# A change to a kernel

A Trainium2 kernel in raw Bass. Each change is traced through the code before it is run; then its result is given, and at the end why.

## The inputs

From the reference program:

~~~python
D_MODEL = 2048
BATCH = 1
SEQ = 256
DEPTH = 2
NORM_EPS = 1e-6
BLOCK = 128
LRU_WIDTH = 1024
LRU_BLOCKS = 8
LRU_BLOCK_DIM = LRU_WIDTH // LRU_BLOCKS
CONV_WIDTH = 4
LRU_C = 8.0
SWA_Q_HEADS = 16
SWA_KV_HEADS = 2
SWA_HEAD_DIM = 64
SWA_GROUP = SWA_Q_HEADS // SWA_KV_HEADS
SWA_WIDTH = SWA_Q_HEADS * SWA_HEAD_DIM
SWA_KV_WIDTH = SWA_KV_HEADS * SWA_HEAD_DIM
WINDOW = 128
EVEN_SPLITS = [LRU_WIDTH, LRU_WIDTH, SWA_WIDTH, SWA_KV_WIDTH, SWA_KV_WIDTH, SWA_WIDTH]
EVEN_IN = sum(EVEN_SPLITS)
EVEN_MIX = LRU_WIDTH + SWA_WIDTH
MLA_HEADS = 8
MLA_Q_RANK = 768
MLA_KV_RANK = 512
MLA_NOPE = 128
MLA_ROPE = 64
MLA_V = 128
MLA_WIDTH = MLA_HEADS * MLA_V
ROPE_THETA = 10000.0
DIFF_HEADS = 8
DIFF_QK = 64
DIFF_V = 2 * DIFF_QK
DIFF_QK_WIDTH = DIFF_HEADS * 2 * DIFF_QK
DIFF_WIDTH = DIFF_HEADS * DIFF_V
DIFF_LAYER_IDX = 1
DIFF_LAMBDA_INIT = 0.8 - 0.6 * math.exp(-0.3 * DIFF_LAYER_IDX)
ODD_IN = sum(ODD_SPLITS)
ODD_MIX = MLA_WIDTH + DIFF_WIDTH
GRID_W = 64
CTX_LEN = 256
def setup_inputs(seed=0):
    out = dict(first_inputs(seed))
    for name, value in second_inputs(seed + 1).items():
        if name != "x":
            out[name + "_2"] = value
    return out
def setup_inputs(seed=0):
    import zlib
    import numpy as np
    out = dict(_drawn_inputs(seed))
    spreads = {}
    factors = {'l0_gate_x_b': 8.0,
     'l0_gate_a_b': 8.0,
     'l0_sinks': 6.919,
     'l1_q_norm': 8.0,
     'l1_kv_norm': 8.0,
     'l1_lambda_q2': 4.414,
     'l1_lambda_k2': 3.03,
     'l1_subln': 4.736,
     'norm_w_2': 4.799,
     'final_norm_w_2': 2.816}
    for name, (base, spread) in spreads.items():
        noise = np.random.default_rng([zlib.crc32(name.encode()), seed]).standard_normal(out[name].shape)
        drawn = base * np.exp(spread * noise) if base else spread * noise
        out[name] = __import__('jax').numpy.asarray(drawn.astype(out[name].dtype))
    for name, factor in factors.items():
        out[name] = (out[name] * factor).astype(out[name].dtype)
    return out
~~~

## The kernel

This version passes the check below. Parts that the changes do not touch are left out, as marked.

~~~python
from contextlib import ExitStack
import numpy as np
import concourse.bass as bass
from concourse import mybir
F32 = mybir.dt.float32
F32R = mybir.dt.float32r
ALU = mybir.AluOpType
ACT = mybir.ActivationFunctionType
AX = mybir.AxisListType.X
ds = bass.ds
P = 128
T = 256
TT = T // P
H = T // 2 + 1
D = 2048
KT = D // P
# ... lines 17 to 23 stand in the diff
C_V = C_K + SWA_KV
C_G = C_V + SWA_KV
# ... lines 26 to 40 left out
COUNT = {s: n for s, n, _ in STAGES}
PIECES = {s: p for s, _, p in STAGES}
BANKS = {"diff": (0, 1, 2, 3), "mla": (2, 3, 0, 4, 1), "ret": (0, 2, 1, 3, 4), "conv": (0, 1, 2, 3)}
BANKS = {s: BANKS.get(s, (0, 1)) for s, _, _ in STAGES}
PAIRS = {"lru": ((0, 1), (2, 3)), "swa": ((2, 3), (0, 1)), "cq": ((2, 3), (0, 1)), "four": ((2, 3), (0, 1)),
# ... lines 46 to 49 left out
for _s, _n, _p in STAGES:
# ... lines 51 to 53 left out
ADA_RING, ADA_N, ADA_K = 4, 512, D // P
_units = [("lru", 2, (4, 5, 5)), ("lru", 3, (4, 5, 5))] + [("swa", i, (1, 5, 6)) for i in range(4)]
_units += [("out0", i, range(8)) for i in (1, 2, 3)]
# ... lines 57 to 71 stand in the diff
LOOPS = {s: [(i, i + 1) for i in range(COUNT[s])] for s in ("lru", "swa", "out0", "cq", "diff", "mla", "out1", "four",
                                                                "out2", "out3")}
# ... lines 74 to 76 left out
ADA_B, G_Q, G_KV, G_SUB, C_X = (1, 0), (1, 96), (1, 102), (1, 106), (1, 107)
CONV3_W, C_CTX, G_FIN = (2, 0), (2, 96), (2, 112)
def constants():
# ... lines 80 to 84 left out
    before = np.where(j > i, 0.0, NEG).astype(f)
# ... lines 86 to 99 left out
    cos64, sin64 = tables((pos[None, :] * freq[:, None]).astype(f))
    rot = rotation(32)
    rot[64:, 64:] = rot[:64, :64]
    first = np.concatenate([ident, band, full, np.concatenate([cos64, cos64], 0),
                            np.concatenate([sin64, sin64], 0), rot], 1)
    inv = (f(10000.0) ** (-np.arange(32, dtype=f) / f(32))).astype(f)
    row = (np.arange(T) // 64).astype(f)
# ... lines 107 to 125 left out
    return np.ascontiguousarray(first, dtype=f), np.ascontiguousarray(second, dtype=f)
def build(nc, d, out, stop_after=None):
    ctx = ExitStack()
    with ctx:
        phase = [ctx]
        def sb(name, shape, dt=F32):
            return phase[0].enter_context(nc.sbuf_tensor(name, shape, dt))
        sems = {}
# ... lines 134 to 142 stand in the diff
        yt = y[:, :].rearrange("p (k n) -> p k n", n=T)
        pc = sb("param_cols", [P, 3, P])
        ident = sb("ident", [P, P])
# ... lines 146 to 152 stand in the diff
        sinks = sb("sinks", [P, 16])
        nlam = sb("neg_lambda", [P, 2])
        stat = sb("stat", [P, 4, 2 * TT])
# ... lines 156 to 159 left out
        cq_stat = sb("latent_stat", [P, 5, 2 * TT])
        dif_stat = sb("diff_stat", [P, 3, 2 * TT])
        pa = ExitStack()
# ... lines 163 to 175 stand in the diff
        act2 = sb("act2_hl", [P, KT, 2 * T], F32R)
        const_b = sb("const_b", [P, 3588])
        fno = sb("fno", [P, 2, T])
        scr_b = sb("scr_b", [P, 4608])
        ret_stat = sb("ret_stat", [P, 3, TT])
        acc_x2 = sb("acc_x2", [P, ADA_N])
# ... lines 182 to 185 left out
        cos64 = const_a[:, 768:1024]
        sin64 = const_a[:, 1024:1280]
        rot64 = const_a[:, 1280:1408]
# ... lines 189 to 200 left out
        prow = y[:, 0:3 * P].rearrange("p (t n) -> p t n", t=3)
        zt = y[:, 16 * T:16 * T + TT * CQ_COLS].rearrange("p (t n) -> p t n", t=TT)
# ... lines 203 to 208 stand in the diff
        weighted = y[:, 4 * T:8 * T].rearrange("p (t n) -> p t n", t=TT)
        PS = ctx.enter_context(nc.psum_tensor("banks", [P, 8, 512], F32))
        def bank(n):
            return PS[:, n, :]
        def half_of(b, n):
            return PS[:, b, n * T:(n + 1) * T]
# ... lines 215 to 223 left out
        s_w = [sem(f"weights_landed{k}") for k in range(RING)]
        s_hi = sem("piece_hi")
        s_lo = sem("piece_lo")
        s_used = sem("piece_used")
        s_full = sem("proj_banks_full")
# ... lines 229 to 235 stand in the diff
        s_cb = sem("const_b_landed")
        s_ctx = sem("ctx_landed")
# ... lines 238 to 249 left out
        s_stw = sem("state_weights")
        s_n = {k: sem(f"norm_{k}") for k in ("sum", "mean", "root", "diag", "rows", "rows_sb", "psum", "tile", "hi", "lo")}
# ... lines 252 to 260 left out
        s_gbias = sem("gate_bias_landed")
        S = {}
        for stage, names in {
            "lru": ("conv", "gates", "gate", "tanh", "sig", "y"),
            "swa": ("keys", "gate", "scores", "max", "exp", "prob", "probT", "probT_sb", "o", "y"),
            "cq": ("squares", "mean", "root", "scaled", "turned", "hi", "lo", "rope_raw", "rot"),
            "diff": ("keys", "gate", "scores", "max", "exp", "prob", "probT", "probT_sb", "o", "sq", "mean", "root", "tok", "tokT", "y"),
            "mla": ("gate", "rot", "rope", "scores", "max", "exp", "prob", "probT", "probT_sb", "o", "y"),
# ... lines 269 to 276 left out
        last = order if stop_after is None else order[:order.index(stop_after) + 1]
# ... lines 278 to 303 left out
        NORM_BANKS = {0: 0, 1: 8, 3: 16, 4: 24, 5: 32}
# ... lines 305 to 307 left out
            return 2 + n % 4 if k == 0 else 4 + n % 3
        def ada_steps(stage, first, i, p):
# ... lines 310 to 316 stand in the diff
                return [(ADA_K * (ADA_FOUR + n) + q, q) for q in steps.get(p, ())]
            if stage == "conv" and 1 <= first < 5:
                return [(ADA_K * (i - 1 + ADA_CONV) + q, q) for q in SIXTEENTHS.get(p, ())]
            return []
# ... lines 321 to 338 stand in the diff
        GROUPS["out2"] = GROUPS["out3"] = [(2 * q, 2) for q in range(8)] + [(KT + f, n) for f, n in FOURS]
        MIX0 = {"out0": 0, "out1": 4, "out2": 9, "out3": 21}
# ... lines 341 to 347 left out
        def _(sp):
            def x_chunk(c):
                part = slice(512 * c, 512 * c + 512)
                sp.dma_start(x[:, :, part], d["x"][0].rearrange("(t p) n -> p t n", p=P)[:, :, part]).then_inc(s_x[c], 16)
            def row_load(ap, tile, first, n):
                sp.dma_start(prow[first:first + n, tile, :], ap).then_inc(s_par[1 + min(tile, 1)], 16)
# ... lines 354 to 430 left out
            def load_ada(stage, i, a, k):
# ... lines 432 to 445 stand in the diff
                        g = PIECE0[stage] + PIECES[stage] * i + p
                        pieces = sources(stage, i, p)
# ... lines 448 to 454 stand in the diff
                            parameter_rows(p - 3)
                        for a, k in ada_steps(stage, first, i, p):
                            if stage == "ret" and first == 0 and k == 0:
                                sp.wait_ge(s_n["psum"], NORM_BANKS[3] + 8)
                            if stage == "four" and first == 1 and k == 0:
                                sp.wait_ge(S["ret"]["o"], COUNT["ret"])
# ... lines 461 to 464 left out
            if stop_after is None:
                for n, (first, end) in enumerate(STORES):
                    sp.wait_ge(s_first, n + 1)
                    sp.dma_start(out[0, 0:P, first:end], x[:, 0, first:end]).then_inc(s_out, 16)
                for n, (first, end) in enumerate(QUARTERS[:2]):
                    sp.wait_ge(s_second, n + 1)
                    sp.dma_start(out[0, P:T, first:end], x[:, 1, first:end]).then_inc(s_out, 16)
                sp.wait_ge(s_out, 16 * (len(STORES) + len(QUARTERS)))
# ... lines 473 to 482 left out
        lru_xc, lru_g, lru_gi, lru_gr, lru_r, lru_u, lru_sg = (
            scr_a[:, 518 + 512 * n:1030 + 512 * n] for n in range(7))
        gate_w = scr_a[:, 4102:4614].rearrange("p (b w n) -> p b w n", b=2, w=2)
# ... lines 486 to 491 stand in the diff
        dif_sq, dif_tok = view(scr_a[:, 2560:3072], 4, P), view(scr_a[:, 3072:3584], TT, T)
        CQ_PARTS = {0: [(0, 512, 0)], 1: [(0, 256, 1), (256, 512, 2)], 2: [(0, 256, 3)]}
        mla_s, mla_t = scr_a[:, 2048:2816], scr_a[:, 2816:3584]
        mla_qr0, mla_qr = scr_a[:, 3584:3840], scr_a[:, 4096:4352]
        ret_qk, ret_tmp, _, _, ret_kc, ret_vc, ret_S, ret_D, ret_xi = (
# ... lines 497 to 505 left out
        gate_rows = scr_b[:, 2560:4608]
# ... lines 507 to 515 left out
        def pcol(which, n, width=1):
            tile, first = which
            return pc[:, tile, ds(first + n, width)]
# ... lines 519 to 559 left out
        def _(pool):
            nc.gpsimd.memset(y[:, 0:3 * P], 0.0)
            nc.gpsimd.memset(ones[:, :], 1.0).then_inc(s_set, 1)
            pool.wait_ge(s_used, 2)
            pool.dma_start(sinks[:, :], d["l0_sinks"].partition_broadcast(P)).then_inc(s_misc, 16)
            pool.dma_start(lg[:, :], d["ret_decay_logit_2"].rearrange("o a h -> (o a h)").partition_broadcast(P))\
                .then_inc(s_misc, 16)
            for n, name in enumerate(("l1_lambda_q1", "l1_lambda_k1", "l1_lambda_q2", "l1_lambda_k2")):
                pool.dma_start(lam_rows[:, n, :], d[name].partition_broadcast(P)).then_inc(s_misc, 16)
            gx = d["l0_gate_x_w"].rearrange("b k n -> k b n")
            ga = d["l0_gate_a_w"].rearrange("b k n -> k b n")
            def gates(i):
                pool.dma_start(gate_w[:, :, 0, :], gx[:, ds(2 * i, 2), :]).then_inc(s_gw, 16)
# ... lines 573 to 578 stand in the diff
            if wanted("ret"):
                pool.wait_ge(S["cq"]["lo"], 4)
                for n in range(CTX_PARTS):
                    pool.wait_ge(s_used, pieces_before("diff", 1) + 4 * n)
                    t, part = n // 4, slice(512 * (n % 4), 512 * (n % 4) + 512)
                    pool.dma_start(ctx_sb[:, t, part], d["ctx_2"][0, t * P:(t + 1) * P, part]).then_inc(s_ctx, 16)
                pool.wait_ge(s_yl, MIX0["out1"] + len(GROUPS["out1"]))
# ... lines 586 to 591 stand in the diff
                pool.wait_ge(s_cb, 16)
# ... lines 593 to 595 left out
                pool.dma_start(gate_rows, d["ada_b_2"][0, 2 * D:3 * D].partition_broadcast(P)).then_inc(s_gbias, 16)
# ... lines 597 to 602 left out
            if wanted("conv"):
                pool.wait_ge(s_n["lo"], NORM_BANKS[5] + 8)
                pool.dma_start(gate_rows, d["ada_b_2"][1, 2 * D:3 * D].partition_broadcast(P)).then_inc(s_gbias, 16)
            if wanted("out3"):
                pool.wait_ge(s_yl, MIX0["out3"] + len(GROUPS["out3"]))
                pool.dma_start(gain_bc, d["final_norm_w_2"].partition_broadcast(P)).then_inc(s_gain, 16)
        @block.scalar
        def _(sc):
            def split(stage):
                def run(i, hook, first=0):
                    for p in range(PIECES[stage]):
                        g = pieces_before(stage, i) + p
                        landed(sc, stage, i, p)
# ... lines 616 to 622 stand in the diff
            def copy(dst, src, **k):
                return nc.scalar.activation(dst, src, ACT.Copy, **k)
# ... lines 625 to 630 left out
            def turned_high(k, n):
                pair, b = TURN_ORDER[k][n], turned_bank(k, n)
                gains = G_L0 if k == 0 else G_L1
                sc.wait_ge(s_n["psum"], NORM_BANKS[k] + n + 1)
# ... lines 635 to 754 left out
            def cq(p, i):
# ... lines 756 to 759 left out
                for t in range(TT):
                    full(sc, "cq", i, 1 + t)
                    z, r = pair_bank("cq", i, t), stat[:, 3, t:t + 1]
                    for first, end, row in CQ_PARTS[i]:
                        nc.scalar.activation(y[:, 512 * t + first:512 * t + end], z[:, first:end], ACT.Square, scale=r,
                                             accum_out=cq_stat[:, row, t:t + 1])
# ... lines 766 to 771 left out
            def cq_end(p, i=2):
# ... lines 773 to 779 left out
                def highs(tiles):
                    for kt in tiles:
                        last = copy(cn[:, kt, 0:T], latent_half(kt), scale=latent_gain(kt))
                    last.then_inc(s["hi"], 1)
# ... lines 784 to 786 left out
                if p == 8:
# ... lines 788 to 794 stand in the diff
                if p == 2:
                    sc.wait_ge(s["y"], i + 1)
                    full(sc, "diff", i, 1)
                    copy(at_q, bank(A), scale=64 ** -0.5).then_inc(s_free, 1)
                    full(sc, "diff", i, 2)
                    copy(at_k, bank(B)).then_inc(s_free, 1)
                    full(sc, "diff", i, 3)
                    copy(at_v[:, 0:T], half_of(C, 0), scale=stat[:, 3, 0:1])
                    nc.scalar.activation(at_g[:, 0:T], half_of(C, 1), ACT.Silu, scale=stat[:, 3, 0:1]).then_inc(s_free, 1)
# ... lines 804 to 806 left out
                    copy(at_v[:, T:2 * T], half_of(3, 0), scale=stat[:, 3, 1:2]).then_inc(s_free, 1)
# ... lines 808 to 815 left out
                if p == 12:
                    sc.wait_ge(s["o"], i + 1)
                    o = view(bank(6), 4, P)
                    for n in range(4):
                        last = nc.scalar.activation(dif_sq[:, n, :], o[:, n, :], ACT.Square,
                                                    accum_out=dif_stat[:, 0, n:n + 1])
# ... lines 822 to 929 left out
            def decay_ready():
# ... lines 931 to 938 stand in the diff
                        **{p: [lambda p=p: norm_hi(k, dst, (p + 1,), bias)] for p in (3, 4, 5, 6)}}
            def after_out(k, sums, bias):
                return norm_steps([root_table, sums, lambda: norm_root(k)], k, act, bias)
            def shift(cols, first):
                return lambda f: cols[:, first + f:first + f + 1]
# ... lines 944 to 948 left out
            def context_scale(t):
                if t == 0:
                    sc.wait_ge(s_croot, 1)
                return copy(ctx_sb[:, t, :], ctx_sb[:, t, :], scale=stat[:, 3, t:t + 1])
            def context_tile(b):
# ... lines 954 to 961 stand in the diff
                                                scale=modc[:, 0, f:f + 1], bias=ada_c[:, f:f + 1])
                last.then_inc(s_n["tile"], 1)
                nc.scalar.drain()
                copy(act2[:, 2 * b:2 * b + 2, 0:T], tmp).then_inc(s_n["hi"], 1)
            def weighted_squares(i, t):
                return nc.scalar.activation(weighted[:, t, :], weighted[:, t, :], ACT.Square,
                                            accum_out=parts[:, TT + t, ds(i, 1)])
# ... lines 969 to 973 left out
            def second_block():
# ... lines 975 to 977 left out
                for t in range(TT):
                    sc.wait_ge(s_free, bank_count("out1", n, t + 1))
                    nc.scalar.activation(junk[:, 512 * t:512 * t + 512], x[:, t, ds(out_cols(n), 512)], ACT.Square,
                                         accum_out=parts[:, t, n:n + 1])
# ... lines 982 to 985 left out
            def decay_to_end():
                sc.wait_ge(s_dec, 1)
                nc.scalar.activation(state_w[:, :, :], state_w[:, :, :], ACT.Exp).then_inc(s_stw, 1)
            def step(post, n, i):
                return lambda: post(n, i)
# ... lines 991 to 1044 left out
            if wanted("out1"):
                n = COUNT["mla"] - 1
                post1, _ = out_sums("out1")
                def out1_and_context(p, i):
# ... lines 1049 to 1061 left out
                    at = {(1, 6): 0, (1, 7): 1, (2, 0): 2, (2, 1): 3, (2, 2): 4, (2, 3): 5, (2, 4): 6, (2, 6): 7}
                    if (i, p) in at:
                        context_tile(at[i, p])
                stage_loop(sc, "out1", split("out1"), out1_and_context, placed({
# ... lines 1066 to 1068 left out
                    3: [step(mla, 4, n)],
                    5: [step(mla, 6, n)],
# ... lines 1071 to 1077 stand in the diff
                    if p == 5:
                        sc.wait_ge(S["ret"]["y"], COUNT["ret"] + 1)
# ... lines 1080 to 1100 left out
            if wanted("out3"):
# ... lines 1102 to 1111 left out
                for t in range(TT):
                    sc.wait_ge(s_added, COUNT["out2"] + n + t + 2)
                    nc.scalar.activation(junk[:, 512 * t:512 * t + 512], x[:, t, ds(out_cols(n), 512)], ACT.Square,
                                         accum_out=parts[:, t, n:n + 1]).then_inc(s_n["sum"], 1)
# ... lines 1116 to 1118 left out
                    if t == 0:
                        for first, end in STORES:
                            copy(x[:, 0, first:end], gained[:, 0, first:end], scale=stat[:, 3, 0:1]).then_inc(s_first, 1)
                        nc.scalar.drain()
                for q, (first, end) in enumerate(QUARTERS[2:]):
                    copy(x[:, 1, first:end], gained[:, 1, first:end], scale=stat[:, 3, 1:2]).then_inc(s_third, 1)
# ... lines 1125 to 1128 left out
        def _(ve):
            drain = nc.vector.drain
# ... lines 1131 to 1179 stand in the diff
                total, mean, near, r = (stat[:, row, 0:n] for row in range(4))
# ... lines 1181 to 1184 left out
                if k == 4:
# ... lines 1186 to 1189 left out
                    stt(mean[:, TT:], mean[:, 0:TT], EPS, mean[:, TT:], ALU.mult, ALU.add).then_inc(s_n["mean"], 1)
                else:
                    ts(mean, total, 1.0 / D, EPS, ALU.mult, ALU.add).then_inc(s_n["mean"], 1)
# ... lines 1193 to 1265 left out
            def norm_steps(first, *args):
                return {2: [first], 3: [lambda: normed(*args, (4,))], 4: [lambda: normed(*args, (5,))],
                        5: [lambda: normed(*args, (6,))], 6: [lambda: normed(*args, (7,)), drain]}
# ... lines 1269 to 1394 left out
            def cq_end(p, i=2):
# ... lines 1396 to 1415 left out
                def lows(group, tiles):
                    ve.wait_ge(s["hi"], group)
# ... lines 1418 to 1420 left out
                    last.then_inc(s["lo"], 1)
# ... lines 1422 to 1427 left out
                if p == 13:
# ... lines 1429 to 1435 stand in the diff
                s = S["diff"]
                if p == 2:
                    drain()
                    ve.wait_ge(s_free, bank_count("diff", i, 2))
# ... lines 1440 to 1455 left out
                if p == 13:
# ... lines 1457 to 1460 left out
                    for t in range(TT):
                        for h in range(2):
                            at = slice(h * P, (h + 1) * P)
# ... lines 1464 to 1593 left out
                ve.sem_inc(S["conv"][name], 1)
            def none(p, i):
                pass
            def step(post, n, i):
                return lambda: post(n, i)
# ... lines 1599 to 1695 left out
                add_by_tile("out2")
# ... lines 1697 to 1793 left out
                split("conv")(0, placed(norm_steps(last_block, *norm5)))
# ... lines 1795 to 1797 left out
            if wanted("out3"):
# ... lines 1799 to 1811 left out
                for t in range(TT):
# ... lines 1813 to 1820 left out
                    ts(mean, parts[:, t, n:n + 1], 1.0 / D, stat[:, 0, t:t + 1], ALU.mult, ALU.add).then_inc(s_n["mean"], 1)
# ... lines 1822 to 1830 left out
                for first, end in QUARTERS[:2]:
                    ts(x[:, 1, first:end], gained[:, 1, first:end], stat[:, 3, 1:2], None, ALU.mult).then_inc(s_second, 1)
        @block.tensor
        def _(te):
# ... lines 1835 to 1841 stand in the diff
                    r = mm(out, hi, a[:, kt, T:2 * T], start=False, stop=False, skip_group_check=True)
                if which[1]:
# ... lines 1844 to 1850 stand in the diff
                if which[0]:
                    mm(out, ah, hi, start=start, stop=False, skip_group_check=True)
                    r = mm(out, al, hi, start=False, stop=False, skip_group_check=True)
                if which[1]:
                    r = mm(out, ah, lo, start=False, stop=stop, skip_group_check=True)
                return r
# ... lines 1857 to 1877 left out
            def half(b, n):
                return PS[:, b, n * T:(n + 1) * T]
# ... lines 1880 to 1888 left out
            def products(stage, i, p, which, tiles):
# ... lines 1890 to 1952 left out
                if stage == "mla":
# ... lines 1954 to 1961 left out
                    if p < 6:
                        if p == 4 and which[0]:
                            enter(stage, i, 2)
                        for t in range(2):
                            kt = CQ_T + 2 * (p - 4) + t
# ... lines 1967 to 1973 stand in the diff
                        return r
                    if p == 6 and which[0]:
# ... lines 1976 to 1983 left out
                if stage == "ret":
# ... lines 1985 to 1999 left out
                    for k in range(TT):
                        if fresh:
                            enter(stage, i, 4 + k)
                        r = tokens(PS[:, 3 + k, 0:384], slot, 128, 384, act2, p, k, first, last, which)
# ... lines 2004 to 2010 stand in the diff
                    hi, lo = (w[:, 1 - b // 2, :, :] for w in blocks)
                    r = tokens_of(bank(b), hi, lo, act, p, b % 2, first, last, which)
# ... lines 2013 to 2031 stand in the diff
                    by_tile = (stage, first) in TILES_APART
                    whole = PIECES[stage] - (RING if by_tile else 0)
# ... lines 2034 to 2041 stand in the diff
                        for k in range(TT):
# ... lines 2043 to 2165 left out
            def cq_end(p, i=2):
# ... lines 2167 to 2176 left out
                if p == 9:
                    te.wait_ge(s["lo"], 2)
# ... lines 2179 to 2185 stand in the diff
                if p == 2:
                    te.wait_ge(s_free, all_left("diff", i))
# ... lines 2188 to 2196 left out
                if p == 10:
                    te.wait_ge(s["probT_sb"], i + 1)
                    v, t2 = halves(at_v), view(dif_t, 2, 384)
                    for h in range(2):
                        at = slice(h * P, (h + 1) * P)
# ... lines 2202 to 2212 left out
            def mla(p, i):
# ... lines 2214 to 2221 left out
                if p == 1:
                    te.wait_ge(s_free, bank_count("mla", i, 5))
                    parts = ((0, 128, 0, P), (128, 384, P, T))
                    for h in range(2):
                        for lo, hi, q0, keys in parts:
                            mm(PS[:, 5 + h, lo:hi], q[:, h, q0:q0 + P], k[:, h, 0:keys], start=lo == 0, stop=False,
                               skip_group_check=True)
                    te.wait_ge(s["rope"], i + 1)
                    for h, (rq, rk) in enumerate(ropes):
                        for lo, hi, q0, keys in parts:
                            r = mm(PS[:, 5 + h, lo:hi], rq[:, q0:q0 + P], rk[:, 0:keys], start=False, stop=True,
                                   skip_group_check=True)
# ... lines 2234 to 2244 left out
            def ret(p, i):
                s = S["ret"]
                if p == 1:
# ... lines 2248 to 2250 left out
                    for n in range(2):
                        for t in range(TT):
                            r = mm(half(6, n), kc[:, 2 * n + t, :], vc[:, t, :], start=t == 0, stop=t == TT - 1,
                                   skip_group_check=True)
# ... lines 2255 to 2261 stand in the diff
                    r.then_inc(s["scores"], 1)
                if p == 7:
# ... lines 2264 to 2267 left out
                    for t in range(TT):
                        at = slice(t * P, (t + 1) * P)
# ... lines 2270 to 2345 left out
            def step(post, n, i):
                return lambda: post(n, i)
# ... lines 2348 to 2375 left out
            if wanted("out1"):
                n = COUNT["mla"] - 1
                def context_pairs(p, i):
                    if i == 1 and p >= 4:
                        context_pair(p - 4)
# ... lines 2381 to 2392 stand in the diff
            if wanted("four"):
                stage_loop(te, "four", run("four"), four, squeezed(ret, COUNT["ret"] - 1))
# ... lines 2395 to 2398 left out
            if wanted("conv"):
                def first_columns():
                    te.wait_ge(s_added, COUNT["out2"] - 1)
                    te.wait_ge(s_acol, ADA_CONV)
                norm(5, x, first_columns, lambda: te.wait_ge(s_added, COUNT["out2"] + 1))
# ... lines 2404 to 2412 left out
def kernel(**inputs):
    import concourse.bacc as bacc
    from concourse.bass_utils import run_bass_kernel_spmd
# ... lines 2416 to 2421 stand in the diff
    out = nc.dram_tensor("out_0", (1, T, D), F32, kind="ExternalOutput").ap()
# ... lines 2423 to 2425 left out
~~~

## The check

Each version is built for the chip and then run in the instruction-level simulator with its race detector on. The run must end, and the outputs must be finite and agree with the reference within bounds. A version can fail by a data race, a semaphore race, a deadlock, NaN or inf, wrong values, a read of memory that it has not written, or a refusal by the build. The simulator fills memory that was never written with NaN and refuses most reads of bytes that still belong to an earlier tile.

## Change 1, to the kernel above

~~~diff
--- before.py
+++ after.py
@@ -17,7 +17,7 @@
 EPS = 1e-6
 N_PARAM, N_MISC = (1, 6, 8), 7
 RING = 4
-SLOT = 1152
+SLOTS = (1024, 1024, 1152, 1152)
 LRU_W = 1024
 SWA_Q, SWA_KV, SWA_D = 1024, 128, 64
 C_K = 2 * LRU_W + SWA_Q
@@ -57,15 +57,12 @@
 _units += [("cq", i, range(8)) for i in (1, 2)] + [("diff", i, (0, 1, 2, 3, 4, 9, 10, 11, 12, 13)) for i in range(4)]
 _units += [("mla", i, (4, 5, 5, 6, 6, 7)) for i in (1, 2, 3)]
 _units += [("out1", 0, (1, 4, 5, 7)), ("out1", 1, range(8))]
-ADA_AT, ADA_SUM = {}, {}
+ADA_AT = {}
 _where = [(s, i, p) for s, i, ps in _units for p in ps]
 for _n, _at in enumerate(_where):
     ADA_AT[_at] = ADA_AT.get(_at, ()) + (_n,)
-_first = [(s, i) for s in ("lru", "kv", "swa", "out0", "cq", "diff", "mla", "out1") for i in range(COUNT[s])]
-for _n in range(8):
-    _s, _i, _p = _where[ADA_K * (_n + 1) - 1]
-    ADA_SUM[_first[_first.index((_s, _i)) + 1]] = _n
 SIXTEENTHS = {2: (0,), 3: (1, 2), 4: (3,), 5: (4, 5), **{p: (p,) for p in range(6, 16)}}
+LATE_STEPS = {p: (2 * p - 16, 2 * p - 15) for p in range(8, 16)}
 FIRST_STEPS = {p: (p - 2,) for p in range(2, 8)}
 OTHER_STEPS = {**{p: (p + 6,) for p in range(6)}, 6: (12, 13), 7: (14, 15)}
 ADA_RET, ADA_FOUR, ADA_CONV, ADA_END = 8, 16, 20, 24
@@ -134,9 +131,9 @@
         def sem(name):
             sems[name] = ctx.enter_context(nc.semaphore(name))
             return sems[name]
-        w_raw = sb("w_raw", [P, RING, SLOT])
-        w_hi = sb("w_hi", [P, RING, SLOT], F32R)
-        w_lo = sb("w_lo", [P, RING, SLOT], F32R)
+        def ring(name, dt=F32):
+            return [sb(f"{name}{k}", [P, n], dt) for k, n in enumerate(SLOTS)]
+        w_raw, w_hi, w_lo = ring("w_raw"), ring("w_hi", F32R), ring("w_lo", F32R)
         x = sb("x_res", [P, TT, D])
         act = sb("act_hl", [P, KT, 2 * T], F32R)
         y = sb("y_mix", [P, 32 * T])
@@ -146,7 +143,9 @@
         ones = sb("ones", [P, P])
         ada_x = sb("ada_x", [P, 96])
         ada_c = sb("ada_c", [P, 32])
-        silu_c = sb("silu_c", [P, 2, KT])
+        silu_c = sb("silu_c", [P, KT])
+        ada_parts = sb("ada_parts", [P, 2, 4, 4])
+        ada_sums = sb("ada_sums", [P, 2, 4])
         modc = sb("mod_cols", [P, 3, KT])
         lg = sb("log_gamma", [P, 2 * RET_H])
         state_w = sb("state_w", [P, RET_H, 4])
@@ -163,13 +162,12 @@
         phase[0] = pa
         const_a = sb("const_a", [P, 1408])
         ada_ring = sb("ada_ring", [P, ADA_RING, ADA_N])
-        acc_x = sb("acc_x", [P, 2, ADA_N])
-        acc_c = sb("acc_c", [P, 2, ADA_N])
+        cond_rows = sb("cond_rows", [P, 2, D])
+        ada_products = sb("ada_products", [P, ADA_N])
         root_row = sb("root_row", [P, T])
         cn = sb("c_norm", [P, CQ_T + CKV_T, 2 * T], F32R)
-        k_raw = sb("k_rope_raw", [P, T])
         k_rot = sb("k_rope", [P, T])
-        scr_a = sb("scr_a", [P, 4864])
+        scr_a = sb("scr_a", [P, 4616])
         pa.close()
         pb = ExitStack()
         phase[0] = pb
@@ -203,6 +201,7 @@
         ctx_sb = y[:, 16 * T:32 * T].rearrange("p (t n) -> p t n", t=TT)
         ada_ring2 = y[:, 16 * T:24 * T].rearrange("p (r n) -> p r n", r=ADA_RING)
         ada_ring3 = const_b[:, 1536:3584].rearrange("p (r n) -> p r n", r=ADA_RING)
+        cond_row2 = y[:, 24 * T:32 * T]
         gain_bc = y[:, 8 * T:16 * T]
         junk = y[:, 0:8 * T]
         gained = ctx_sb
@@ -229,7 +228,8 @@
         s_free = sem("proj_banks_free")
         s_aw = [sem(f"ada_landed{k}") for k in range(ADA_RING)]
         s_au = sem("ada_piece_used")
-        s_aps = sem("ada_cols_in_psum")
+        s_aps = sem("ada_rows_in_psum")
+        s_cond = sem("condition_rows_landed")
         s_acol = sem("ada_cols_read")
         s_gw = sem("gate_w_landed")
         s_fno = sem("fno_landed")
@@ -310,7 +310,7 @@
             if (stage, first, p) in ADA_AT:
                 return [(a, a % ADA_K) for a in ADA_AT[stage, first, p]]
             if stage == "ret":
-                return [(ADA_K * (i + ADA_RET) + q, q) for q in SIXTEENTHS.get(p, ())]
+                return [(ADA_K * (i + ADA_RET) + q, q) for q in (SIXTEENTHS if first else LATE_STEPS).get(p, ())]
             if stage == "four" and first >= 1 or stage == "out2" and first == 0 and p < 8:
                 n = (i - 1) // 2 if stage == "four" else 3
                 steps = FIRST_STEPS if stage == "four" and i % 2 else OTHER_STEPS
@@ -321,18 +321,11 @@
         def ada_ring_of(stage):
             return {"ret": ada_ring2, "four": ada_ring3, "out2": ada_ring3, "conv": ada_ring3}.get(stage, ada_ring)
         def ada_group(stage, first, i):
-            if (stage, first) in ADA_SUM:
-                n = ADA_SUM[stage, first]
-                at = (7, 10, 13) if stage == "diff" else (6, 3, 6) if stage == "cq" else (7, 5, 7)
-                return n, 4 * n, at[0], acc_x[:, n % 2, :], acc_c[:, n % 2, :], at[1], at[2], None
-            if stage == "ret" and first > 0 or stage == "four" and first == 0:
-                n = i - 1 if stage == "ret" else COUNT["ret"] - 1
-                return n + ADA_RET, 4 * n + 48, 7, acc_x2, None, 0, 2, None
             if stage == "four" and first in (3, 5, 7) or stage == "out2" and first == 1:
                 n = (i - 3) // 2 if stage == "four" else 3
-                return n + ADA_FOUR, None, 7, acc_x2, None, 1, 2, 3 - n
+                return n + ADA_FOUR, 1, 2, 3 - n
             if stage == "conv" and 2 <= first < 6:
-                return i - 2 + ADA_CONV, None, 7, acc_x2, None, 0, 2, i - 2
+                return i - 2 + ADA_CONV, 0, 2, i - 2
             return None
         FOURS = [(4 * q, 4) for q in range(4)]
         GROUPS = {"out0": FOURS, "out1": [FOURS[0], FOURS[2], FOURS[3], (4, 2), (6, 2)]}
@@ -432,14 +425,14 @@
                 if not isinstance(a, int) or a >= ADA_RING:
                     sp.wait_ge(s_au, a - (ADA_RING - 1))
                 layer = 1 if stage in ("ret", "conv") else 0
-                if stage in ("four", "out2"):
-                    first = 3 * D - ADA_N * (a // ADA_K - ADA_FOUR + 1)
+                if stage in ("four", "out2", "conv"):
+                    first = (i - 1) * ADA_N + 2 * D if layer else 3 * D - ADA_N * (a // ADA_K - ADA_FOUR + 1)
+                    w = d["ada_w_2"].rearrange("l (t p) n -> p l t n", p=P)[:, layer, k, ds(first, ADA_N)]
                 else:
-                    first = {"ret": i * ADA_N, "conv": (i - 1) * ADA_N + 2 * D}
-                    first = first[stage] if stage in first else a // ADA_K * ADA_N
-                w = d["ada_w_2"].rearrange("l (t p) n -> p l t n", p=P)
-                sp.dma_start(ada_ring_of(stage)[:, k % ADA_RING, :], w[:, layer, k, ds(first, ADA_N)])\
-                    .then_inc(s_aw[k % ADA_RING], 16)
+                    first = (i if layer else a // ADA_K) * ADA_N + k // ADA_RING * P
+                    q = k % ADA_RING
+                    w = d["ada_turned"][layer, ds(first, P), q * ADA_N:(q + 1) * ADA_N]
+                sp.dma_start(ada_ring_of(stage)[:, k % ADA_RING, :], w).then_inc(s_aw[k % ADA_RING], 16)
             def unit(stage):
                 def load(i, hook, first=0):
                     for p in range(PIECES[stage]):
@@ -448,7 +441,7 @@
                         if not isinstance(g, int) or g >= RING:
                             sp.wait_ge(s_lo, g - (RING - 1))
                         for dst, src in pieces:
-                            sp.dma_start(dst(w_raw[:, p % RING, :]), src).then_inc(s_w[p % RING], 16)
+                            sp.dma_start(dst(w_raw[p % RING][:, :]), src).then_inc(s_w[p % RING], 16)
                         if stage == "lru" and first == 0 and p < 3:
                             x_chunk(p + 1)
                         if stage == "lru" and first == 0 and 3 <= p < 6:
@@ -486,6 +479,7 @@
         swa_q, swa_g = scr_a[:, 0:512], scr_a[:, 512:1024]
         swa_k, swa_v = scr_a[:, 1024:1280], view(scr_a[:, 1280:1408], TT, 64)
         swa_vT = scr_a[:, 2944:3200]
+        k_raw = scr_a[:, 4352:4608]
         swa_s, swa_t = scr_a[:, 1408:2944], scr_a[:, 2944:4480]
         at_q, at_k, at_v, at_g = (scr_a[:, 512 * n:512 * n + 512] for n in range(4))
         dif_s, dif_t = scr_a[:, 2048:3584], scr_a[:, 3584:4352]
@@ -573,6 +567,8 @@
                 pool.dma_start(gate_w[:, :, 1, :], ga[:, ds(2 * i, 2), :]).then_inc(s_gw, 16)
             gates(0)
             pool.dma_start(const_a[:, :], d["const_a"][:, P:]).then_inc(s_misc, 16)
+            pool.dma_start(cond_rows[:, 0, :], d["c_2"][0].partition_broadcast(P)).then_inc(s_cond, 16)
+            pool.dma_start(cond_rows[:, 1, :], d["c_ctx_2"].partition_broadcast(P)).then_inc(s_cond, 16)
             with pool.Fori(1, COUNT["lru"]) as i:
                 pool.wait_ge(S["lru"]["gates"], i)
                 gates(i)
@@ -586,6 +582,8 @@
                 pool.dma_start(gain_bc, d["final_norm_gain"].partition_broadcast(P)).then_inc(s_gain, 16)
                 pool.wait_ge(s_acol, ADA_RET)
                 pool.dma_start(const_b[:, :], d["const_b"]).then_inc(s_cb, 16)
+                pool.wait_ge(s_n["psum"], NORM_BANKS[3] + 8)
+                pool.dma_start(cond_row2, d["c_2"][0].partition_broadcast(P)).then_inc(s_cond, 16)
             if wanted("four"):
                 f = d["fno_w_2"].rearrange("o g (c p) n -> p (o g) c n", p=P)
                 back = d["fno_w_back"].rearrange("g (c p) n -> p g c n", p=P)
@@ -616,7 +614,7 @@
                         if not isinstance(g, int) or g >= RING:
                             sc.wait_ge(s_used, g - (RING - 1))
                         for dst, src in layouts(stage, i, p):
-                            last = nc.scalar.activation(dst(w_hi[:, p % RING, :]), src(w_raw[:, p % RING, :]), ACT.Copy)
+                            last = nc.scalar.activation(dst(w_hi[p % RING][:, :]), src(w_raw[p % RING][:, :]), ACT.Copy)
                         last.then_inc(s_hi, 1)
                         hook(p)
                 return run
@@ -788,7 +786,7 @@
                     highs(range(4, 8))
                 if p == 11:
                     sc.wait_ge(s["turned"], 2)
-                    copy(k_raw[:, :], half_of(5, 0)).then_inc(s["rope_raw"], 1)
+                    copy(k_raw, half_of(5, 0)).then_inc(s["rope_raw"], 1)
                     highs(range(8, 10))
             def diff(p, i):
                 s = S["diff"]
@@ -931,8 +929,13 @@
                 sc.wait_ge(s_pc, 5)
             def conditions():
                 sc.wait_ge(s_pc, 4)
-                nc.scalar.activation(silu_c[:, 0, :], pc[:, 1, C_X[1]:C_X[1] + KT], ACT.Silu)
-                nc.scalar.activation(silu_c[:, 1, :], pc[:, 2, C_CTX[1]:C_CTX[1] + KT], ACT.Silu)
+                nc.scalar.activation(silu_c[:, :], pc[:, 1, C_X[1]:C_X[1] + KT], ACT.Silu)
+                sc.wait_ge(s_cond, 32)
+                for c in range(2):
+                    nc.scalar.activation(cond_rows[:, c, :], cond_rows[:, c, :], ACT.Silu)
+            def second_conditions():
+                sc.wait_ge(s_cond, 48)
+                nc.scalar.activation(cond_row2, cond_row2, ACT.Silu)
             def norm_steps(first, *args):
                 k, dst, bias = args
                 return {2: [*first, lambda: norm_hi(k, dst, range(4), bias)],
@@ -954,8 +957,6 @@
                 tmp = halves(norm_scratch(3)[0][:, b, :])
                 sc.wait_ge(s_n["psum"], NORM_BANKS[3] + b + 1)
                 sc.wait_ge(s_mgain, 1 if b < 6 else 2)
-                if b == 0:
-                    sc.wait_ge(s_aps, ADA_RET)
                 for h in range(2):
                     f = 2 * b + h
                     last = nc.scalar.activation(tmp[:, h, :], halves(context_bank(b))[:, h, :], ACT.Identity,
@@ -1071,7 +1072,7 @@
                     7: [y_ready("mla"), *mixes("out1", 4)]}))
             if wanted("ret"):
                 stage_loop(sc, "ret", split("ret"), ret, placed({
-                    **norm_steps([second_block], 4, act, shift(ada_x, 0)), 10: [decay_to_end], 14: [lambda: sc.wait_ge(s_stw, 2)]}))
+                    **norm_steps([second_block], 4, act, shift(ada_x, 0)), 7: [second_conditions], 10: [decay_to_end], 14: [lambda: sc.wait_ge(s_stw, 2)]}))
             if wanted("four"):
                 def four_and_mix(p, i):
                     four(p, i)
@@ -1131,49 +1132,55 @@
             tt = nc.vector.tensor_tensor
             stt = nc.vector.scalar_tensor_tensor
             ts = nc.vector.tensor_scalar
-            def ada_column(stage, group):
-                n, first, bank, _, c, _, _, row = group
-                ve.wait_ge(s_aps, n + 1)
-                if row is not None:
-                    ve.wait_ge(s_gbias, 32 if stage == "conv" else 16)
-                    rows = gate_rows[:, ds(row * ADA_N, ADA_N)]
-                    tt(rows, PS[:, bank, :], rows, ALU.add).then_inc(s_acol, 1)
-                    return
-                r = tt(ada_x[:, ds(first, 4)], PS[:, bank, 500:504], pcol(ADA_B, first, 4), ALU.add)
-                if c is not None:
-                    r = tt(ada_c[:, ds(first, 4)], PS[:, bank, 504:508], pcol(ADA_B, first, 4), ALU.add)
-                r.then_inc(s_acol, 1)
-            def ada_step(stage, a, k):
-                if stage in ("ret", "four", "out2", "conv"):
-                    sums = ((0, acc_x2[:, :]),)
-                else:
-                    n = a // ADA_K % 2
-                    sums = ((1, acc_c[:, n, :]), (0, acc_x[:, n, :]))
+            def ada_row(stage, group):
+                n, _, _, row = group
+                ve.wait_ge(s_aps, n - ADA_FOUR + 1)
+                ve.wait_ge(s_gbias, 32 if stage == "conv" else 16)
+                rows = gate_rows[:, ds(row * ADA_N, ADA_N)]
+                tt(rows, PS[:, 7, :], rows, ALU.add).then_inc(s_acol, 1)
+            def ada_step(stage, i, a, k):
                 ve.wait_ge(s_aw[k % ADA_RING], (a - k) * 4 + 16 * (k // ADA_RING + 1))
                 w = ada_ring_of(stage)[:, k % ADA_RING, :]
-                for c, acc in sums:
-                    cond = silu_c[:, c, k:k + 1]
+                if stage in ("four", "out2", "conv"):
+                    cond = silu_c[:, k:k + 1]
                     if k == 0:
-                        last = ts(acc, w, cond, None, ALU.mult)
+                        ts(acc_x2[:, :], w, cond, None, ALU.mult).then_inc(s_au, 1)
                     else:
-                        last = stt(acc, w, cond, acc, ALU.mult, ALU.add)
+                        stt(acc_x2[:, :], w, cond, acc_x2[:, :], ALU.mult, ALU.add).then_inc(s_au, 1)
+                    drain()
+                    return
+                q, n = k % ADA_RING, 1 if stage == "ret" else 2
+                part = slice(q * ADA_N, (q + 1) * ADA_N)
+                for c in reversed(range(n)):
+                    row = cond_row2[:, part] if stage == "ret" else cond_rows[:, c, part]
+                    last = stt(ada_products[:, :] if c else w, w, 1.0, row, ALU.mult, ALU.mult,
+                               accum_out=ada_parts[:, c, k // ADA_RING, q:q + 1])
                 last.then_inc(s_au, 1)
                 drain()
+                if k < ADA_K - 1:
+                    return
+                for c in range(n):
+                    nc.vector.tensor_reduce(ada_sums[:, c, :], ada_parts[:, c, :, :], AX, ALU.add)
+                drain()
+                first = i * 4 + 48 if stage == "ret" else a // ADA_K * 4
+                for c in range(n):
+                    r = tt((ada_x, ada_c)[c][:, ds(first, 4)], ada_sums[:, c, :], pcol(ADA_B, first, 4), ALU.add)
+                drain().then_inc(s_acol, 1)
             def split(stage):
                 def run(i, hook, first=0):
                     for p in range(PIECES[stage]):
                         g = pieces_before(stage, i) + p
                         ve.wait_ge(s_hi, g + 1)
                         for dst, src in layouts(stage, i, p):
-                            last = tt(dst(w_lo[:, p % RING, :]), src(w_raw[:, p % RING, :]),
-                                      dst(w_hi[:, p % RING, :]).bitcast(F32), ALU.subtract)
+                            last = tt(dst(w_lo[p % RING][:, :]), src(w_raw[p % RING][:, :]),
+                                      dst(w_hi[p % RING][:, :]).bitcast(F32), ALU.subtract)
                         last.then_inc(s_lo, 1)
                         hook(p)
                         group = ada_group(stage, first, i)
-                        if group and p == group[6]:
-                            ada_column(stage, group)
+                        if group and p == group[2]:
+                            ada_row(stage, group)
                         for a, k in ada_steps(stage, first, i, p):
-                            ada_step(stage, a, k)
+                            ada_step(stage, i, a, k)
                 return run
             def root(k):
                 n = root_columns(k)
@@ -1429,7 +1436,7 @@
                     ve.wait_ge(s["rot"], 1)
                     rot = at_q[:, 0:T]
                     tt(rot, half_of(6, 0), sin64, ALU.mult)
-                    tt(k_rot[:, :], k_raw[:, :], cos64, ALU.mult)
+                    tt(k_rot[:, :], k_raw, cos64, ALU.mult)
                     drain()
                     tt(k_rot[:, :], k_rot[:, :], rot, ALU.add).then_inc(s["lo"], 1)
             def diff(p, i):
@@ -1835,7 +1842,7 @@
             mm = nc.tensor.matmul
             HIGHS, LOWS, ALL = (True, False), (False, True), (True, True)
             def features(out, slot, c, a, kt, start, stop, which=ALL):
-                hi, lo = w_hi[:, slot, c:c + P], w_lo[:, slot, c:c + P]
+                hi, lo = w_hi[slot][:, c:c + P], w_lo[slot][:, c:c + P]
                 r = None
                 if which[0]:
                     mm(out, hi, a[:, kt, 0:T], start=start, stop=False, skip_group_check=True)
@@ -1844,7 +1851,7 @@
                     r = mm(out, lo, a[:, kt, 0:T], start=False, stop=stop, skip_group_check=True)
                 return r
             def tokens(out, slot, c, n, a, kt, t, start, stop, which=ALL):
-                return tokens_of(out, w_hi[:, slot, c:c + n], w_lo[:, slot, c:c + n], a, kt, t, start, stop, which)
+                return tokens_of(out, w_hi[slot][:, c:c + n], w_lo[slot][:, c:c + n], a, kt, t, start, stop, which)
             def tokens_of(out, hi, lo, a, kt, t, start, stop, which=ALL):
                 ah, al = a[:, kt, t * P:(t + 1) * P], a[:, kt, T + t * P:T + (t + 1) * P]
                 r = None
@@ -1967,7 +1974,7 @@
                             st, sp_ = p == 4 and t == 0, p == 5 and t == 1
                             for h in range(2):
                                 r = features(half(C, h), slot, t * 512 + h * 256, cn, kt, st and h == 0, sp_, which)
-                            hi, lo = (w[:, slot, t * 512:(t + 1) * 512].rearrange("p (h n) -> p h n", h=2)[:, :, P:2 * P]
+                            hi, lo = (w[slot][:, t * 512:(t + 1) * 512].rearrange("p (h n) -> p h n", h=2)[:, :, P:2 * P]
                                       for w in (w_hi, w_lo))
                             for k in range(TT):
                                 r = tokens_of(half(3, k), hi, lo, cn, kt, k, st and k == 0, sp_, which)
@@ -2004,7 +2011,7 @@
                         if last and k == 0:
                             filled(r)
                     return r
-                blocks = [w[:, slot, 0:1024].rearrange("p (a b n) -> p b a n", a=2, b=2) for w in (w_hi, w_lo)]
+                blocks = [w[slot][:, 0:1024].rearrange("p (a b n) -> p b a n", a=2, b=2) for w in (w_hi, w_lo)]
                 for b in range(4):
                     if fresh:
                         enter(stage, i, 1 + b)
@@ -2013,19 +2020,9 @@
                     if last and b < 3:
                         filled(r)
                 return r
-            def ada_sums(group):
-                n, _, bank, x_sum, c_sum, _, _, row = group
-                te.wait_ge(s_au, ADA_K * (n + 1))
-                if row is not None:
-                    mm(PS[:, bank, :], ones[:, :], x_sum[:, :], start=True, stop=True, skip_group_check=True)\
-                        .then_inc(s_aps, 1)
-                    return
-                for c, acc in enumerate((x_sum, c_sum) if c_sum is not None else (x_sum,)):
-                    for b in range(4):
-                        at = 500 + 4 * c + b
-                        last = mm(PS[:, bank, at:at + 1], acc[:, b * P:(b + 1) * P], ones[:, 0:1], start=True, stop=True,
-                                  skip_group_check=True)
-                last.then_inc(s_aps, 1)
+            def ada_row(group):
+                te.wait_ge(s_au, ADA_K * (group[0] + 1))
+                mm(PS[:, 7, :], ones[:, :], acc_x2[:, :], start=True, stop=True, skip_group_check=True).then_inc(s_aps, 1)
             def run(stage):
                 def unit(i, hook, first=0):
                     group = ada_group(stage, first, i)
@@ -2034,8 +2031,8 @@
                     for p in range(whole):
                         if isinstance(i, int) and i == 0:
                             inputs_ready(stage, p)
-                        if group and p == group[5]:
-                            ada_sums(group)
+                        if group and p == group[1]:
+                            ada_row(group)
                         project(stage, i, p).then_inc(s_used, 1)
                         hook(p)
                     if by_tile:
@@ -2179,7 +2176,7 @@
                     turned((10, 8, 9))
                 if p == 11:
                     te.wait_ge(s["rope_raw"], 1)
-                    mm(half(6, 0), rot64, k_raw[:, :], start=True, stop=True, skip_group_check=True).then_inc(s["rot"], 1)
+                    mm(half(6, 0), rot64, k_raw, start=True, stop=True, skip_group_check=True).then_inc(s["rot"], 1)
             def diff(p, i):
                 s = S["diff"]
                 q, k = halves(at_q), halves(at_k)
@@ -2255,7 +2252,6 @@
                     r.then_inc(s["state"], 1)
                 if p == 5:
                     te.wait_ge(s["rope"], i + 1)
-                    te.wait_ge(s_acol, i + ADA_RET + 1)
                     for j in range(TT):
                         r = mm(half(7, j), ret_qk[:, T + j * P:T + (j + 1) * P], ret_qk[:, 0:T], start=True, stop=True,
                                skip_group_check=True)
@@ -2381,12 +2377,11 @@
                     if i == 2 and p < 4:
                         context_pair(p + 4)
                 stage_loop(te, "out1", run("out1"), context_pairs, placed({
-                    0: [lambda: te.wait_ge(s_acol, 6), step(mla, 0, n)], 1: [step(mla, 1, n)], 3: [step(mla, 4, n)],
+                    0: [step(mla, 0, n)], 1: [step(mla, 1, n)], 3: [step(mla, 4, n)],
                     5: [step(mla, 6, n)]}))
             if wanted("ret"):
                 def first_columns():
                     te.wait_ge(s_free, all_left("out1", 2))
-                    te.wait_ge(s_acol, ADA_RET)
                     te.wait_ge(s_n["tile"], NORM_TILES[3] + 8)
                 norm(4, x, first_columns, lambda: te.wait_ge(s_free, BANK0["ret"]))
                 stage_loop(te, "ret", run("ret"), ret, placed({15: [lambda: te.wait_ge(s_cb, 16)]}))
@@ -2416,6 +2411,7 @@
     nc = bacc.Bacc("TRN2", target_bir_lowering=False, num_devices=1)
     arrays = {name: np.ascontiguousarray(inputs[name]) for name in _INS}
     arrays["const_a"], arrays["const_b"] = constants()
+    arrays["ada_turned"] = np.ascontiguousarray(inputs["ada_w_2"][:, :, 0:2 * D].transpose(0, 2, 1))
     arrays["fno_w_back"] = np.ascontiguousarray(np.roll(inputs["fno_w_2"][0, :, ::-1, :], 1, axis=1))
     drams = {name: nc.dram_tensor(f"in_{name}", a.shape, mybir.dt.from_np(a.dtype), kind="ExternalInput").ap()
              for name, a in arrays.items()}
~~~

### Trace

1. Hunks in order.
   - `SLOTS` replaces `SLOT`; the three weight rings become lists of four tensors.
   - `ADA_SUM` goes; `LATE_STEPS` comes for the first `ret` unit.
   - `silu_c` shrinks; `ada_parts`, `ada_sums`, `cond_rows`, `ada_products` are new; `acc_x`, `acc_c`, `k_raw` go; `scr_a` goes from 4864 to 4616.
   - `cond_row2` = `y[24T:32T]`; new semaphore `s_cond`.
   - `ada_group` keeps only gate rows; `load_ada` reads `ada_turned`.
   - `k_raw` = `scr_a[:, 4352:4608]`.
   - Pool gets three condition DMAs; Scalar gets Silu on the rows; `s_aps, ADA_RET` leaves `context_tile`.
   - Vector `ada_step` becomes a row dot product; `ada_column` goes.
   - PE loses column sums and three `s_acol` waits.
   - The host adds `ada_turned`.

2. Slot widths. Does a piece wider than 1024 land in slot 0 or 1? In `mla`, pieces 4 and 5 use two 512 blocks, 1024 columns. Two heads of 192 over six query tiles give 2304 columns; in pieces 6 and 7 that is 1152 each, slots 2 and 3. The printed `ret` product reads up to 128+384 = 512 columns, and the `blocks` view `0:1024`. Other layouts are left out. What is printed agrees with (1024, 1024, 1152, 1152).

3. Space, in bytes per partition.
   - Rings 3·4352·4 = 52224; x 16384; act 32768; y 32768; pc, ident and ones 2560: 136704.
   - Small printed tensors add about 1440: 138144.
   - Phase a: 5632 + 8192 + 16384 + 2048 + 1024 + 20480 + 1024 + 18464 = 73248, taking `cn` as 6+4 tiles.
   - Total 211392. The Trainium skill gives about 208 KiB usable.
   - About 1,400 bytes remain for the four left-out small allocations. Tight, not shown to overflow.

4. Dot-product arithmetic. For group n, step k: `first` = 512n + 128·(k//4), q = k%4, loading `ada_turned[layer, first:first+128, 512q:512q+512]`.
   - k=0: block 0, chunk 0. k=6: block 1, chunk 2. k=15: block 3, chunk 3.
   - Each accumulates w·silu(c) into `ada_parts[:, c, k//4, q]`. Reducing the last axis of [P,4,4] gives [P,4], added to `pcol(ADA_B, first, 4)`.
   - Partition p of block b is column 512n+128b+p, matching the column layout. `ret` with i=7 ends at row 4096, the size of `ada_turned`; `ada_x` ends at 48+32 = 80 of 96.

5. Vector hazards. `reversed(range(n))` runs c=1 into `ada_products` first, and only then overwrites `w` for c=0, so c=1 does not read products. A `drain()` follows before the reduce, another before the add, and `drain().then_inc(s_acol, 1)` publishes it. A semaphore on a drain is the standalone barrier the Trainium skill's PSUM page describes. Both tensor inputs start at partition 0, so the different-quadrant hang does not apply. Ring reload waits for `s_au`, raised by the c=0 instruction that last touches the slot.

6. Ring counts. Vector waits `(a-k)*4 + 16*(k//4+1)`; 16 steps over four slots give 64 per slot and group, so this holds for k=0 (16 above base) and k=15 (64). In the first `ret` unit, piece 8 loads k=0,1; piece 10 loads k=4, needing `s_au` ≥ 129, met by Vector's k=0 after lo of piece 8. Piece 15 loads k=14, needing k=10, done in Vector's piece 13. No cycle.

7. Condition rows in layer 0. Can Scalar stick on `s_cond` 32? Pool's DMAs follow `s_used` 2, which needs only pieces 0 and 1. `conditions` first waits on `s_pc` 4, whose rows are loaded from piece 3 on; its exact call is left out. Vector reads after a `s_hi` wait; ScalarE is strict FIFO by the Trainium skill's tensor page, so a hi piece issued after the Silu covers it. That is how `silu_c` was protected too. The wait for 32 is the full count of both DMAs, and the third DMA is issued only after norm 3's transposes.

8. `cond_row2` overlays the second tile of `ctx_sb`. Could the DMA overwrite context rows? Pool waits `s_n["psum"]` ≥ `NORM_BANKS[3] + 8` = 24, so the transposes of all eight context pairs have read them. Scalar's `second_conditions` is hook 7; norm keys are 2 to 6, so no dict key collides. Vector's first `ret` step is at piece 8, after `s_hi` of piece 8, issued after that Silu. `ada_ring2` occupies only 16T to 24T. Fourier outputs go to tiles from KT on, later than the last `ret` step. `norm_scratch(4)` is left out.

9. Is the lost `sc.wait_ge(s_aps, ADA_RET)` needed, since `act2` lies over `ada_ring` and `cond_rows`? Tile b=1 writes bytes 4096 to 8192 of the phase, and `ada_ring` starts at 5632; `s_mgain` 1 might not cover group 7. The units count 6+12+24+16+40+18+12 = 128 steps, so the last is `out1` unit 1, piece 7.
   - The old code had PE make group 7's sums in unit 2 at piece 5 while tile 0 awaited them at key (1,6). That works only if hooks carry the previous unit's index, as `step(mla, 0, n)` inside `out1` also shows. So tile 0 runs in unit 2, piece 6.
   - That piece's weights were loaded after `sp.wait_ge(s_lo, g - (RING - 1))`, which reaches unit 2 lo instructions that Vector issued after step 127. Scalar waits for that landing. The ordering survives.

10. Earlier `s_acol` 8. Pool now may load `const_b` as early as the end of `out1` unit 1. It first waits for the last `s_yl` group of `out1`, so the `mla` outputs are finished. `const_b` at 32768 to 47120 now covers the tail of `root_row` and part of `cn`, both finished operands as far as printed lines show.

11. Removed PE waits. `s_acol` 6, `ADA_RET` and `i + ADA_RET + 1` protected columns 500 to 507 of projection banks and bank 7. No column sums are written to PSUM any more, so there is nothing for those matmuls to overwrite early. Scalar's reads of `ada_c` still wait on `s_mgain`; `ada_x` for norm 4 is ordered through the lo-to-load chain of step 9.

12. Gate rows. n=16 to 19 wait `s_aps` 1 to 4, n=20 to 23 wait 5 to 8, and PE raises one per row. `s_acol` still reaches 20 before norm 5. For unit 3 of `four`, Vector waits for PE's row at piece 2 before step 0 of the next group rewrites `acc_x2` in the same piece.

13. `k_raw` in `scr_a`. `gate_w` (4102 to 4614) and `swa_t` (to 4480) overlap it, but belong to stages finished before `cq_end`. `dif_t` stops at 4352, so the `diff` posts do not touch it. 4614 fits in 4616.

14. Forecast: a pass. The riskiest new access is `act2` over the ring and `cond_rows` without the old wait; `sp.wait_ge(s_lo, g - (RING - 1))` closes it. Remaining doubt is the narrow space margin and the left-out scratch and layout lines.

Verdict before the run: it passes the check (chance of passing: 77 in 100).

### Result

The version passed the check. It also gave the right result on a Trainium2 chip.

## Why change 1 passed

A near version failed with a data race:

~~~text
RaceCondition: Single-core race (core 0)
WRITE(ada_products) without proper synchronization with prior op WRITE(ada_products) which is DVE instruction #105, but this WRITE is only synchronized with DVE instructions through #99.
[cut]
~~~

From that version to this one:

~~~diff
--- before.py
+++ after.py
@@ -1152,13 +1152,12 @@
                 q, n = k % ADA_RING, 1 if stage == "ret" else 2
                 part = slice(q * ADA_N, (q + 1) * ADA_N)
-                for c in range(n):
+                for c in reversed(range(n)):
                     row = cond_row2[:, part] if stage == "ret" else cond_rows[:, c, part]
-                    products = acc_x2 if stage == "ret" else ada_products
-                    last = stt(products[:, :], w, 1.0, row, ALU.mult, ALU.mult,
+                    last = stt(ada_products[:, :] if c else w, w, 1.0, row, ALU.mult, ALU.mult,
                                accum_out=ada_parts[:, c, k // ADA_RING, q:q + 1])
                 last.then_inc(s_au, 1)
+                drain()
                 if k < ADA_K - 1:
                     return
-                drain()
                 for c in range(n):
                     nc.vector.tensor_reduce(ada_sums[:, c, :], ada_parts[:, c, :, :], AX, ALU.add)
~~~

The weakest place is the scratch output of the row products in `ada_step`. In layer 0 each step issues two `stt` instructions, and only their `accum_out` is wanted. `ada_products[:, :] if c else w` sends c=1 to the scratch and c=0 into the ring slot. `reversed(range(n))` makes c=1 read `w` before c=0 overwrites it. The unconditional `drain()` then separates one step's scratch write from the next, also where one piece runs two steps.

The near version wrote both conditions' products into `ada_products`, one after the other, and drained only after the last step of a group. Its message names this: a WRITE of `ada_products` after DVE instruction #105, synchronized only through #99. The pair is likely c=0 and c=1 of one step; two steps run in one piece would clash as well.

The rule comes from the message: two Vector writes to the same bytes need ordering although one engine issues both. The Trainium skill's VectorE page measures the hazard for a read after a write, not for two writes. The products are never read, so harm on a chip from the near version is unclear (not run).

The trace in hindsight. The forecast was right. Step 5 came closest: it followed the c=1-then-c=0 order and the drain before the reduce. It did not say that two writes of `ada_products` must be ordered, which is what the near run shows, and step 14 ranked another access as riskiest.

One detail of step 11 is wrong: the removed `at` tuples put the old column sums in bank 7, and in bank 6 for `cq`, not in the projection banks, which the printed `BANKS` and `PAIRS` number 0 to 4; its conclusion stands. Recounted: 211392 bytes, 128 steps and `s_au` ≥ 129 all hold.

Steps 2, 3, 7, 8, 9, 10, 11 and 13 rested partly on left-out layouts, small buffers, hook indices or stage order. The build settles step 3's space doubt. The clean run settles, for the simulator, the overlays and removed waits.

To carry over. When a Vector reduction with `accum_out` also writes a throwaway output, list every instruction that writes that scratch and find the drain or wait between each two, even if nobody reads it.
